# A change to a kernel

A Trainium2 kernel in raw Bass. Each change is traced through the code before it is run; then its result is given, and at the end why.

## The inputs

From the reference program:

~~~python
D_MODEL = 1024
BATCH = 1
SEQ = 2048
DEPTH = 1
DEC_BATCH = 8
DEC_SEQ = 16
PAST_LEN = 512
CHUNK = 64
D_MIX = 2 * D_MODEL
D_SSM = D_MIX // 2
SSD_HEAD_DIM = 64
N_SSD_HEADS = D_SSM // SSD_HEAD_DIM
N_SSD_GROUPS = 2
D_STATE = 128
CONV_W = 4
CONV_DIM = D_SSM + 2 * N_SSD_GROUPS * D_STATE
D_ATT = D_MIX - D_SSM
ATT_HEAD_DIM = 128
N_ATT_HEADS = D_ATT // ATT_HEAD_DIM
N_KV_HEADS = 2
IDX_HEADS = 8
IDX_DIM = 64
TOPK_MAX = 256
Q_BLOCK = 128
ALPHA = (2.0 * DEPTH) ** 0.25
BETA = (8.0 * DEPTH) ** -0.25
LN_EPS = 1e-5
RMS_EPS = 1e-5
SPLITS = (D_SSM,
          CONV_DIM,
          N_SSD_HEADS,
          N_ATT_HEADS * ATT_HEAD_DIM,
          N_KV_HEADS * ATT_HEAD_DIM,
          N_KV_HEADS * ATT_HEAD_DIM,
          D_ATT,
          IDX_HEADS * IDX_DIM,
          IDX_DIM,
          IDX_HEADS)
D_IN = sum(SPLITS)
kernel_name = 'hybrid_ssd_dsa_streaming_step'
F32 = jnp.float32
_drawn_inputs = setup_inputs
def setup_inputs(seed: int = 0) -> dict:
    key = jax.random.key(seed)
    ks = jax.random.split(key, 18)
    nrm = jax.random.normal
    dt0 = jnp.exp(jax.random.uniform(ks[9], (N_SSD_HEADS,), minval=math.log(1e-3), maxval=math.log(1e-1)))
    return {
        'x_prompt': nrm(ks[0], (BATCH, SEQ, D_MODEL), F32),
        'x_sample': nrm(ks[1], (DEC_BATCH, DEC_SEQ, D_MODEL), F32),
        'cache_k': nrm(ks[2], (DEC_BATCH, PAST_LEN, N_KV_HEADS, ATT_HEAD_DIM), F32),
        'cache_v': nrm(ks[3], (DEC_BATCH, PAST_LEN, N_KV_HEADS, ATT_HEAD_DIM), F32),
        'cache_kidx': nrm(ks[4], (DEC_BATCH, PAST_LEN, IDX_DIM), F32),
        'state_ssm': 0.1 * nrm(ks[5], (DEC_BATCH, N_SSD_HEADS, SSD_HEAD_DIM, D_STATE), F32),
        'state_conv': nrm(ks[6], (DEC_BATCH, CONV_W - 1, CONV_DIM), F32),
        'w_in': nrm(ks[7], (D_MODEL, D_IN), F32) * D_MODEL ** -0.5,
        'conv_w': nrm(ks[8], (CONV_W, CONV_DIM), F32) * CONV_W ** -0.5,
        'conv_b': 0.01 * nrm(ks[10], (CONV_DIM,), F32),
        'dt_bias': dt0 + jnp.log(-jnp.expm1(-dt0)),
        'a_log': jnp.log(jax.random.uniform(ks[11], (N_SSD_HEADS,), minval=1.0, maxval=16.0)),
        'd_skip': 1.0 + 0.1 * nrm(ks[12], (N_SSD_HEADS,), F32),
        'ssd_norm_w': 1.0 + 0.1 * nrm(ks[13], (D_SSM,), F32),
        'w_out': nrm(ks[14], (D_MIX, D_MODEL), F32) * (D_MIX ** -0.5) * BETA,
        'ln_g': 1.0 + 0.1 * nrm(ks[15], (D_MODEL,), F32),
        'ln_b': 0.01 * nrm(ks[16], (D_MODEL,), F32),
    }
def setup_inputs(seed=0):
    import zlib
    import numpy as np
    out = dict(_drawn_inputs(seed))
    spreads = {}
    factors = {'conv_b': 3.419, 'd_skip': 2.823, 'ln_b': 5.74}
    for name, (base, spread) in spreads.items():
        noise = np.random.default_rng([zlib.crc32(name.encode()), seed]).standard_normal(out[name].shape)
        drawn = base * np.exp(spread * noise) if base else spread * noise
        out[name] = __import__('jax').numpy.asarray(drawn.astype(out[name].dtype))
    for name, factor in factors.items():
        out[name] = (out[name] * factor).astype(out[name].dtype)
    return out
~~~

## The kernel

This version passes the check below. Parts that the changes do not touch are left out, as marked.

~~~python
from contextlib import ExitStack
import numpy as np
import concourse.bass as bass
from concourse import mybir
from concourse.alu_op_type import AluOpType as ALU
F32 = mybir.dt.float32
BF16 = mybir.dt.bfloat16
I32 = mybir.dt.int32
F32R = mybir.dt.float32r
ACT = mybir.ActivationFunctionType
P = 128
D = 1024
SEQ = 2048
# ... lines 14 to 16 left out
H, HP, NS = 16, 64, 128
DS = H * HP
CONVC = DS + 4 * NS
AH, HD, KVG = 8, 128, 2
IH, ID = 8, 64
TOPK = 256
TOPK_S = (PAST + NT) // 4
LS = PAST + NT
# ... lines 25 to 28 left out
KT = D // P
TILES = SEQ // P
ST = TILES
TOK = SEQ + P
C_ZS, C_XBC, C_DT, C_Q, C_K, C_V, C_ZA, C_QI, C_KI, C_WI = (
    0, 1024, 2560, 2576, 3600, 3856, 4112, 5136, 5648, 5712)
D_IN = 5720
CUTS = [(c, min(512, TOK - c)) for c in range(0, TOK, 512)]
PARTS = [(0, 0), (1, 0), (0, 1)]
SEL0 = TOPK // P
SEL = [ST] + list(range(SEL0, TILES))
def keys_of(t):
    return LS if t == ST else P * (t + 1)
SOFF = {}
# ... lines 43 to 55 left out
CONV_ROWS = NB * 3 + 4 + 1
# ... lines 57 to 73 left out
def wait(eng, sem, value):
    if value > 0:
        eng.wait_ge(sem, value)
SBUF_END = 229344
class Build:
    def __init__(self, nc, ins, outs):
# ... lines 80 to 89 left out
        self.v_p, self.v_s = (a.rearrange("b s g d -> (b s) (g d)") for a in (self.v_p, self.v_s))
        self.ki_p, self.ki_s = self.ki_p.rearrange("b s d -> (b s) d"), self.ki_s.rearrange("b s d -> (b s) d")
        self.featT = nc.dram_tensor("featT", [22, P, TOK], F32).ap()
        self.gate_s = nc.dram_tensor("gate_s", [TOK, DS], F32).ap()
        self.gate_a = nc.dram_tensor("gate_a", [TOK, DS], F32).ap()
        self.x_conv = nc.dram_tensor("x_conv", [DS // P, P, TOK], F32).ap()
        self.y_ssd = nc.dram_tensor("y_ssd", [TOK, DS], F32).ap()
        self.x_parts = nc.dram_tensor("x_parts", [2, P, KT, TOK], F32).ap()
        self.y_att = nc.dram_tensor("y_att", [TOK, DS], F32).ap()
    def mask(self, t):
        m = self.S[:, 0:(SALL + 1) // 2].bitcast(BF16)
        return m[:, SOFF[t]:SOFF[t] + keys_of(t)]
    def map(self, stage, offset):
        nc, at = self.nc, [offset]
        def place(name, shape, dt=F32):
            n = int(np.prod(shape[1:])) * (2 if dt in (BF16, mybir.dt.int16) else 4)
            t = nc.alloc_sbuf_tensor_at(f"{stage}_{name}", shape, dt, offset=self.base + at[0])
            at[0] += -(-n // 32) * 32
            assert self.base + at[0] <= SBUF_END, (stage, name, at[0])
            place.end = at[0]
            return t
        return place
    def x_tile(self, t):
        return self.x_s if t == ST else self.x_p[t * P:(t + 1) * P, :]
    def w_cols(self, c, n):
        return self.w_rows[:, :, c:c + n]
def semaphores(nc, ctx):
    def sem(name):
        s = ctx.enter_context(nc.semaphore(name))
        ctx.callback(nc.gpsimd.sem_clear, s)
        return s
    return sem
def stage_index_proj(nc, b):
    with ExitStack() as ctx:
        sem = semaphores(nc, ctx)
# ... lines 125 to 147 stand in the diff
                sp.dma_start(b.ident[:, :], b.ins["c_ident"]).then_inc(c_in, 16)
                def load(t):
                    wait(sp, x_turned, t - 2)
# ... lines 151 to 159 stand in the diff
            def _(pool):
                def store_keys(j):
                    n = len(tiles_of[j])
                    pool.wait_ge(ki_out, j + 1)
                    if j == NC - 1:
                        pool.dma_start(b.ki_s, kst[:, j % 2, 0, :]).then_inc(ki_st[j % 2], 16)
                    else:
                        pool.dma_start(b.ki_p[j * 512:(j + 1) * 512, :].rearrange("(n p) d -> p n d", p=P),
# ... lines 168 to 186 stand in the diff
                    wait(pe, dw_out, j)
                    for i, t in enumerate(tiles_of[j]):
# ... lines 189 to 210 stand in the diff
                        if n >= 3:
                            fq = n - 3 - (n - 3) // 5
                            if (n - 3) % 5 < 4:
                                pe.wait_ge(q_hi, 2 * (fq + 1))
                                pe.wait_ge(q_lo, 2 * (fq + 1))
# ... lines 216 to 243 stand in the diff
                        if f < 4:
                            for r in range(2):
                                rows = slice(r * ID, (r + 1) * ID)
                                cp(b.qs[rows, 2 * f + r, c0:c0 + w], PS[rows, 4 + n % 3, 0:w]).then_inc(q_hi, 1)
                        else:
                            cp(kdw[0:NR, c0:c0 + w], PS[0:NR, 4 + n % 3, 0:w]).then_inc(k_raw, 1)
                            act.wait_ge(k_raw, c + 1)
# ... lines 251 to 259 stand in the diff
                    n = len(tiles_of[j])
# ... lines 261 to 290 stand in the diff
                dve.wait_ge(dw_out, NC + 1)
def stage_scores(nc, b):
    with ExitStack() as ctx:
        sem = semaphores(nc, ctx)
        PS, S = b.PS, b.S
        m = b.map("scores", b.par_end)
        relu = m("relu", [P, 4, 512])
        kiS = m("kiS", [P, 2, NB, LS], F32R)
        qpad = m("qpad", [P, 2, NB, P], F32R)
        kc = S[:, SALL - 2048:SALL].rearrange("p (n c) -> p n c", c=ID)
        rows = relu[0:CONV_ROWS, 0:3, :].rearrange("p n c -> p (n c)")
        rows_in, par_turned, par_out = sem("rows_in"), sem("par_turned"), sem("par_out")
        kc_in, kc_turned, kc_hi, kc_lo = sem("kc_in"), sem("kc_turned"), sem("kc_hi"), sem("kc_lo")
        pad_zero, pad_done, new_done = sem("pad_zero"), sem("pad_done"), sem("new_done")
        sim_ready, relu_done, acc_done = sem("sim_ready"), sem("relu_done"), sem("acc_done")
        items = [(t, c, w) for t in SEL for c, w in even_pieces(keys_of(t))]
        n_s = IH * len(even_pieces(LS))
        units = [(item, h, len(items[i:i + 2])) for i in range(0, len(items), 2)
                 for h in range(IH) for item in items[i:i + 2]]
        with nc.Block() as block:
            @block.sync
            def _(sp):
                sp.dma_start(kc, b.cache_kidx.rearrange("b (k p) d -> p (b k) d", p=P)).then_inc(kc_in, 16)
                sp.dma_start(rows[0:NB * 3, :], b.ins["state_conv"].rearrange("b j c -> (b j) c")
                             ).then_inc(rows_in, 16)
                sp.dma_start(rows[NB * 3:NB * 3 + 4, :], b.ins["conv_w"]).then_inc(rows_in, 16)
                sp.dma_start(rows[NB * 3 + 4:, :], b.ins["conv_b"].unsqueeze(0)).then_inc(rows_in, 16)
            @block.tensor
            def _(pe):
                pe.wait_ge(kc_in, 16)
                for s in range(NB):
                    wait(pe, kc_lo, s - 1)
                    for i in range(4):
                        last = nc.tensor.transpose(PS[0:ID, s % 2, i * P:(i + 1) * P], kc[:, 4 * s + i, :],
                                                   b.ident[:, :])
                    last.then_inc(kc_turned, 1)
                pe.wait_ge(rows_in, 48)
                for f in range(CONVC // P):
                    last = nc.tensor.transpose(PS[:, 7, f * CONV_ROWS:(f + 1) * CONV_ROWS],
                                               rows[:, f * P:(f + 1) * P], b.ident[0:CONV_ROWS, 0:CONV_ROWS])
# ... lines 331 to 334 left out
                for n, ((t, c0, w), h, _) in enumerate(units):
                    wait(pe, relu_done, n - 7)
                    out = PS[:, n % 8, 0:w]
                    if t == ST:
                        pe.wait_ge(pad_done, n + 1)
                        for s in range(NB):
                            for part in range(2):
                                last = nc.tensor.matmul(out, qpad[:, n % 2, s, :], kiS[:, part, s, c0:c0 + w],
                                                        start=(s == 0 and part == 0),
                                                        stop=(s == NB - 1 and part == 1))
                    else:
                        for part in range(2):
                            last = nc.tensor.matmul(out, b.qs[:, h, t * P:(t + 1) * P], b.ks[:, part, c0:c0 + w],
                                                    start=(part == 0), stop=(part == 1))
                    last.then_inc(sim_ready, 1)
            @block.scalar
            def _(act):
                for s in range(NB):
                    act.wait_ge(kc_turned, s + 1)
                    for r in range(2):
                        last = nc.scalar.copy(kiS[r * ID:(r + 1) * ID, 0, s, 0:PAST], PS[0:ID, s % 2, :])
# ... lines 356 to 359 left out
                for n, ((t, c0, w), h, _) in enumerate(units):
                    act.wait_ge(sim_ready, n + 1)
                    wait(act, acc_done, n - 3)
                    nc.scalar.activation(relu[:, n % 4, 0:w], PS[:, n % 8, 0:w], ACT.Relu, scale=ID ** -0.5
                                         ).then_inc(relu_done, 1)
            @block.vector
            def _(dve):
                v = nc.vector
                for part in range(2):
                    v.tensor_copy(kiS[:, part, :, PAST:LS], b.ks[:, part, SEQ:TOK].rearrange("p (b t) -> p b t", b=NB)
                                  ).then_inc(new_done, 1)
                for s in range(NB):
                    dve.wait_ge(kc_hi, s + 1)
                    for r in range(2):
                        last = v.tensor_tensor(kiS[r * ID:(r + 1) * ID, 1, s, 0:PAST], PS[0:ID, s % 2, :],
                                               kiS[0:ID, 0, s, 0:PAST], ALU.subtract)
                    last.then_inc(kc_lo, 1)
                for n, ((t, c0, w), h, turns) in enumerate(units):
# ... lines 378 to 387 left out
                for t in range(SEL0, TILES):
                    end = SOFF[t] + keys_of(t)
                    v.memset(S[0:CHUNK, end - CHUNK:end], FLOOR)
            @block.gpsimd
            def _(pool):
                nc.gpsimd.memset(qpad[:].bitcast(F32), 0.0).then_inc(pad_zero, 1)
                pool.wait_ge(pad_zero, 1)
                for n in range(n_s):
                    if n >= 2:
                        pool.wait_ge(sim_ready, n - 1)
                    for s in range(NB):
                        last = nc.gpsimd.tensor_copy(qpad[:, n % 2, s, s * NT:(s + 1) * NT],
                                                     b.qs[:, units[n][1], SEQ + s * NT:SEQ + (s + 1) * NT])
                    last.then_inc(pad_done, 1)
def stage_project(nc, b):
    with ExitStack() as ctx:
        sem = semaphores(nc, ctx)
        PS, S = b.PS, b.S
        m = b.map("project", b.work)
        HALF = [(0, 9), (9, TILES + 1)]
        HW = 9 * P
        xp = [m("xh3", [P, KT, HW], F32R), m("xl3", [P, KT, HW], F32R)]
        raw = m("raw3", [P, 2, 4, 2 * P])
        wp = [m("wh3", [P, 2, KT, 2 * P], F32R), m("wl3", [P, 2, KT, 2 * P], F32R)]
# ... lines 412 to 426 left out
        raw_in = [sem("raw_in0"), sem("raw_in1")]
        w_hi, w_lo = sem("w_hi"), sem("w_lo")
        x_in = [sem(f"x_in{i}") for i in range(3)]
        proj, proj_out = sem("proj"), sem("proj_out")
        st_out = [nc.alloc_semaphore(name=f"st_out{i}") for i in range(4)]
# ... lines 432 to 440 left out
        cols = fcols + tcols
# ... lines 442 to 462 left out
        with nc.Block() as block:
            @block.sync
            def _(sp):
                def load_x(hf, cuts):
                    t0, t1 = HALF[hf]
                    for k, (c0, w) in enumerate(even_pieces((t1 - t0) * P)):
                        if k not in cuts:
                            continue
                        if hf:
                            sp.wait_ge(proj, used[NBLK // 2 - 2] + (c0 + w) // P)
                        for i in range(2):
                            sp.dma_start(xp[i][:, :, c0:c0 + w].bitcast(F32),
                                         b.x_parts[i, :, :, t0 * P + c0:t0 * P + c0 + w]).then_inc(x_in[k], 16)
# ... lines 476 to 484 left out
                for dst, src in ((dtb, "dt_bias"), (aneg, "a_log")):
                    sp.dma_start(dst[:, :], b.ins[src].partition_broadcast(P)).then_inc(dt_in, 16)
                for blk in range(NBLK):
# ... lines 488 to 502 left out
                    for kh in range(2):
                        wait(sp, w_lo, 2 * blk + kh - 1)
                        sp.dma_start(raw[:, kh], b.w_rows[:, 4 * kh:4 * kh + 4, cols[blk % len(cols)]:
                                                          cols[blk % len(cols)] + 2 * P]).then_inc(raw_in[kh], 16)
# ... lines 507 to 511 left out
            def _(pe):
                r = 0
                for blk in range(NBLK):
                    hf, n = blk // len(cols), blk % len(cols)
                    pe.wait_ge(w_hi, 2 * blk + 2)
                    pe.wait_ge(w_lo, 2 * blk + 2)
                    while r < used[blk]:
                        _, _, kind, i, c0, w = outs[r]
                        wait(pe, proj_out, r - 7)
                        if n == 0 and i == 0:
                            k = r - (used[blk - 1] if blk else 0)
                            pe.wait_ge(x_in[k], 32 * (hf + 1))
# ... lines 524 to 533 left out
                        last.then_inc(proj, 1)
                        r += 1
            @block.scalar
            def _(act):
                def high(blk):
                    if blk < NBLK:
                        if blk >= 2:
                            act.wait_ge(proj, used[blk - 2])
                        for kh in range(2):
                            act.wait_ge(raw_in[kh], 16 * (blk + 1))
                            nc.scalar.copy(wp[0][:, blk % 2, 4 * kh:4 * kh + 4, :], raw[:, kh]).then_inc(w_hi, 1)
# ... lines 545 to 547 left out
                for blk in range(NBLK):
# ... lines 549 to 557 left out
                    while r < used[blk]:
                        _, n, kind, i, c0, w = outs[r]
                        act.wait_ge(proj, r + 1)
                        wait(act, st_out[r % 4], 16 * (r // 4))
                        dst, src = st[:, r % 4, 0:w], PS[:, r % 8, 0:w]
# ... lines 563 to 570 left out
            def _(pool):
                def low(blk):
                    if blk < NBLK:
                        for kh in range(2):
                            pool.wait_ge(w_hi, 2 * blk + kh + 1)
                            nc.gpsimd.tensor_tensor(wp[1][:, blk % 2, 4 * kh:4 * kh + 4, :], raw[:, kh],
                                                    wp[0][:, blk % 2, 4 * kh:4 * kh + 4, :], ALU.subtract
                                                    ).then_inc(w_lo, 1)
# ... lines 579 to 590 left out
            def _(dve):
# ... lines 592 to 638 left out
                v.tensor_tensor(room[:, :], want[:, :], above[:, :], ALU.subtract).then_inc(sel, 1)
# ... lines 640 to 666 left out
                v.tensor_tensor(dt, dt, dtb[:, :].unsqueeze(1).to_broadcast([P, NTL, H]), ALU.add).then_inc(pre_v, 1)
# ... lines 668 to 687 left out
def stage_conv(nc, b):
    with ExitStack() as ctx:
        sem = semaphores(nc, ctx)
        sb = b.map("conv", b.free)
        PS = b.PS
# ... lines 693 to 700 left out
        tok_in, x_in = [sem("tok_in0"), sem("tok_in1")], [sem(f"x_in{i}") for i in range(3)]
# ... lines 702 to 705 left out
        with nc.Block() as block:
            @block.sync
            def _(sp):
# ... lines 709 to 713 left out
                def load_x(f):
                    wait(sp, turned, 5 * (f - 2))
                    sp.dma_start(x[:, f % 3, :], b.x_conv[f]).then_inc(x_in[f % 3], 16)
# ... lines 717 to 725 left out
                for i in range(NF // 4):
                    sp.wait_ge(l_out, i + 1)
                    cols = slice(512 * i, 512 * (i + 1))
                    sp.dma_start(b.conv_p.rearrange("b j c -> (b j) c")[:, cols], ends[i][0:3, :]).then_inc(l_st, 16)
                    sp.dma_start(b.conv_s.rearrange("b j c -> (b j) c")[:, cols], ends[i][3:27, :]).then_inc(l_st, 16)
# ... lines 731 to 748 left out
            def _(act):
                def rows_out(f):
                    for j, (t0, n) in enumerate(GRP):
                        act.wait_ge(turned, 5 * f + j + 1)
                        nc.scalar.copy(b.xtok[:, t0:t0 + n, f * P:(f + 1) * P],
                                       PS[:, 1 + j, 0:n * P].rearrange("p (n c) -> p n c", c=P)).then_inc(turned_out, 1)
# ... lines 755 to 757 left out
                for f in range(XF):
                    act.wait_ge(x_in[f % 3], 16 * (f // 3 + 1))
# ... lines 760 to 779 left out
def stage_ssd(nc, b):
    with ExitStack() as ctx:
        sem = semaphores(nc, ctx)
        sb = b.map("ssd", b.free)
        PS = b.PS
# ... lines 785 to 807 left out
        c_in, sn_in = sem("c_in"), sem("sn_in")
# ... lines 809 to 826 left out
        with nc.Block() as block:
            @block.sync
            def _(sp):
                for dst, src in ((upto, "c_upto"), (all_, "c_all"), (later, "c_later"), (seq, "c_seq")):
                    sp.dma_start(dst[:], b.ins[src]).then_inc(c_in, 16)
                sp.dma_start(dsk[:, :], b.ins["d_skip"].partition_broadcast(P)).then_inc(c_in, 16)
# ... lines 833 to 857 left out
            def _(pe):
                mm = nc.tensor.matmul
                pe.wait_ge(c_in, 16 * 5)
                def head(t):
                    v, cols = int(t == ST), slice(t * P, (t + 1) * P)
# ... lines 863 to 885 left out
                for t in range(NTL):
                    cols = slice(t * P, (t + 1) * P)
# ... lines 888 to 1008 left out
            def _(dve):
                v = nc.vector
                dve.wait_ge(c_in, 16 * 5)
                v.memset(b.eps[:, :], EPS)
                v.memset(St[:, :], 0.0).then_inc(s_new, 1)
                def cums(t):
                    dve.wait_ge(head_ready, t + 1)
                    wait(dve, ex_ready, t - 2)
                    v.tensor_copy(e3[:, t % 3, H:3 * H], PS[:, 6, 0:2 * H]).then_inc(cum_in, 1)
# ... lines 1018 to 1041 left out
                for t in range(NTL):
# ... lines 1043 to 1055 left out
                    v.tensor_tensor(heads(y[:, :]), heads(PS[:, 4:6, :].rearrange("p a c -> p (a c)")),
                                    bc(ex[:, t % 3, H:2 * H], HP), ALU.mult).then_inc(yo_used, 1)
# ... lines 1058 to 1085 left out
            def _(pool):
                gp = nc.gpsimd
                pool.wait_ge(c_in, 16 * 5)
# ... lines 1089 to 1129 left out
def stage_attend(nc, b):
    with ExitStack() as ctx:
        sem = semaphores(nc, ctx)
        PS = b.PS
# ... lines 1134 to 1150 left out
        c_in, c_zero, c_cast = sem("c_in"), sem("c_zero"), sem("c_cast")
        kv_in, kv_hi, kv_lo = [sem(f"kv_in{j}") for j in range(TILES // 4)], sem("kv_hi"), sem("kv_lo")
        q_in, q_hi, q_lo = sem("q_in"), sem("q_hi"), sem("q_lo")
# ... lines 1154 to 1204 left out
        with nc.Block() as block:
            @block.sync
            def _(sp):
# ... lines 1208 to 1216 left out
                sp.dma_start(lg[0:3, 4, 0:SEQ], b.ins["c_pos"]).then_inc(c_in, 16)
                sp.dma_start(lg[0:3, 5, 0:AH * P], b.ins["c_slope"][:, 0].rearrange("r h c -> r (h c)")
                             ).then_inc(c_in, 16)
                sp.dma_start(lg[:, 5, AH * P:2 * AH * P], b.ins["c_near"].rearrange("p h c -> p (h c)")
                             ).then_inc(c_in, 16)
                def load_q(n):
                    t, g = n // KVG, n % KVG
                    wait(sp, q_lo, n)
                    sp.dma_start(qraw[:], b.featT[12 + GH * g:12 + GH * (g + 1), :, t * P:(t + 1) * P].rearrange(
                        "h p c -> p h c")).then_inc(q_in, 16)
                def rows(a, n):
                    t, g = n // KVG, n % KVG
                    return a[t * P:(t + 1) * P, g * GH * HD:(g + 1) * GH * HD]
                def load_gate(n):
                    wait(sp, att_ready, n - 1)
                    sp.dma_start(za[:, n % 2, :], rows(b.gate_a, n)).then_inc(za_in[n % 2], 16)
# ... lines 1233 to 1240 left out
                for n in range(NU):
# ... lines 1242 to 1244 left out
                    sp.dma_start(rows(b.y_att, n), att[:, n % 2, :]).then_inc(att_st[n % 2], 16)
# ... lines 1246 to 1250 left out
            def _(pool):
                def parts(n):
# ... lines 1253 to 1255 left out
                    nc.gpsimd.tensor_copy(qp[0][:, n % 2], qraw[:]).then_inc(q_hi, 1)
                    pool.wait_ge(q_hi, n + 1)
                    nc.gpsimd.tensor_tensor(qp[1][:, n % 2], qraw[:], qp[0][:, n % 2], ALU.subtract
                                            ).then_inc(q_lo, 1)
# ... lines 1260 to 1269 left out
            def _(pe):
                mm = nc.tensor.matmul
                pe.wait_ge(c_cast, 4)
                def piece(hc, i):
# ... lines 1274 to 1278 left out
                    if j == 0 and i == 0:
                        pe.wait_ge(q_lo, n + 1)
# ... lines 1281 to 1284 left out
                    for e, (d0, dw) in enumerate(pieces(w, 512)):
# ... lines 1286 to 1289 left out
                        end = k0 + dw == keys_of(t)
# ... lines 1291 to 1322 left out
            def _(act):
                cp = nc.scalar.copy
                def keys_values(j):
                    act.wait_ge(kv_in[j], 64)
                    for g in range(KVG):
                        cp(kp[0][:, g, 512 * j:512 * (j + 1)], lg[:, g, 512 * j:512 * (j + 1)]).then_inc(kv_hi, 1)
                    for i in range(2):
                        t = 4 * j + 2 * i
                        cp(vp[0][:, t:t + 2, :], v_raw(j, i)).then_inc(kv_hi, 1)
# ... lines 1332 to 1341 left out
                def block(n, kb):
# ... lines 1343 to 1345 left out
                    cp(pt[0][:, c % 3].rearrange("p h c -> p (h c)"), PS[:, PT_BANK[c % 3], :]).then_inc(pt_hi, 1)
                def out(n):
                    act.wait_ge(o_ready, n + 1)
                    wait(act, b_ready, n)
                    cp(oT[:, :], PS[:, 6, :]).then_inc(o_out, 1)
                schedule(piece, exps, block, nothing, out, nothing)
            @block.vector
            def _(dve):
# ... lines 1354 to 1361 left out
                dve.wait_ge(c_in, 48)
# ... lines 1363 to 1365 left out
                v.tensor_copy(identb[:, :], b.ident[:, :]).then_inc(c_cast, 1)
                dve.wait_ge(c_cast, 4)
                def keys_values(j):
                    for g in range(KVG):
                        cols = slice(512 * j, 512 * (j + 1))
# ... lines 1371 to 1398 left out
                def block(n, kb):
                    c = block0[n] + kb
                    dve.wait_ge(pt_hi, c + 1)
                    v.tensor_tensor(pt[1][:, c % 3].rearrange("p h c -> p (h c)"), PS[:, PT_BANK[c % 3], :],
                                    pt[0][:, c % 3].rearrange("p h c -> p (h c)"), ALU.subtract).then_inc(pt_lo, 1)
# ... lines 1404 to 1414 left out
def stage_attend_sample(nc, b):
    with ExitStack() as ctx:
        sem = semaphores(nc, ctx)
        sb = b.map("sample", b.masks_end)
        PS = b.PS
# ... lines 1420 to 1438 left out
        c_in, c_zero, c_cast = sem("c_in"), sem("c_zero"), sem("c_cast")
        kT_in, q_in, za_in = sem("kT_in"), sem("q_in"), sem("za_in")
        kin_in, v_in = [sem("kin_in0"), sem("kin_in1")], [sem("v_in0"), sem("v_in1")]
        qz, q_hi, q_lo = sem("qz"), sem("q_hi"), sem("q_lo")
        new_hi, new_lo = sem("new_hi"), sem("new_lo")
        k_turned, k_hi, k_lo = sem("k_turned"), sem("k_hi"), sem("k_lo")
# ... lines 1445 to 1450 left out
        NR = (TILES + 2) // 2
# ... lines 1452 to 1454 left out
        with nc.Block() as block:
            @block.sync
            def _(sp):
# ... lines 1458 to 1471 left out
                sp.dma_start(q[:], b.featT[12:20, :, SEQ:TOK].rearrange("h p c -> p h c")).then_inc(q_in, 16)
                shift = SEQ - P - PAST
                sp.dma_start(tab[0:3, 0:LS], b.ins["c_pos"][:, shift:shift + LS]).then_inc(c_in, 16)
                sp.dma_start(tab[0:3, LS:LS + P].rearrange("r (h c) -> r h c", c=NT), b.ins["c_slope"][:, 1, :, 0:NT]
                             ).then_inc(c_in, 16)
                sp.dma_start(tab[:, LS + P:], b.ins["c_near_s"]).then_inc(c_in, 16)
# ... lines 1478 to 1499 left out
                for i in range(2):
                    sp.wait_ge(kr_st[i], 16 * len(range(i, NR, 2)))
                sp.wait_ge(att_st, 16 * AH)
            @block.tensor
            def _(pe):
                mm = nc.tensor.matmul
                def turn_keys(s):
                    pe.wait_ge(kin_in[s % 2], 16 * (s // 2 + 1))
                    for g in range(KVG):
                        wait(pe, k_lo, KVG * (s - 1) + g + 1)
# ... lines 1510 to 1513 left out
                def logits(s):
                    pe.wait_ge(k_lo, KVG * (s + 1))
                    wait(pe, p_ready, s)
                    for i, (c0, w) in enumerate(cuts):
# ... lines 1518 to 1523 left out
                        end = c0 + w == LS
# ... lines 1525 to 1545 left out
                def rows(j):
# ... lines 1547 to 1554 left out
                pe.wait_ge(q_lo, KVG)
# ... lines 1556 to 1567 left out
            def _(act):
                cp = nc.scalar.copy
                def keys_high(s):
                    for g in range(KVG):
                        act.wait_ge(k_turned, KVG * s + g + 1)
                        cp(kp[0][:, g, s, 0:PAST], PS[:, g, :]).then_inc(k_hi, 1)
                def values_high(s):
                    act.wait_ge(v_in[s % 2], 32 * (s // 2 + 1))
                    wait(act, o_ready, s - 1)
                    cp(vp[0][:, s % 2], vraw[:, s % 2]).then_inc(v_hi, 1)
                def row_out(j):
# ... lines 1579 to 1581 left out
                    cp(krow[:, j % 2, 0:w], PS[:, 7, 0:w]).then_inc(kr_out, 1)
# ... lines 1583 to 1588 left out
                for s in range(NB):
# ... lines 1590 to 1597 left out
                    cp(pt[0][:, :], PS[:, 4:6, :].rearrange("p a c -> p (a c)")[:, 0:LP]).then_inc(pt_hi, 1)
# ... lines 1599 to 1602 left out
            def _(dve):
# ... lines 1604 to 1608 left out
                v.tensor_copy(identb[:, :], b.ident[:, :]).then_inc(c_cast, 1)
# ... lines 1610 to 1612 left out
                dve.wait_ge(c_in, 48)
# ... lines 1614 to 1617 left out
                def keys_low(s):
                    for g in range(KVG):
                        dve.wait_ge(k_hi, KVG * s + g + 1)
                        v.tensor_tensor(kp[1][:, g, s, 0:PAST], PS[:, g, :], kp[0][:, g, s, 0:PAST], ALU.subtract
                                        ).then_inc(k_lo, 1)
# ... lines 1623 to 1627 left out
                for g in range(KVG):
                    dve.wait_ge(new_hi, g + 1)
                    v.tensor_tensor(kp[1][:, g, :, PAST:LS], kT[:, g, SEQ:].rearrange("p (b t) -> p b t", b=NB),
                                    kp[0][:, g, :, PAST:LS], ALU.subtract).then_inc(new_lo, 1)
                values_low(0)
                for s in range(NB):
# ... lines 1634 to 1643 left out
                    v.tensor_tensor(pt[1][:, :], PS[:, 4:6, :].rearrange("p a c -> p (a c)")[:, 0:LP], pt[0][:, :],
                                    ALU.subtract).then_inc(pt_lo, 1)
# ... lines 1646 to 1659 left out
            def _(pool):
# ... lines 1661 to 1664 left out
                def part(x, g):
# ... lines 1666 to 1668 left out
                for g in range(KVG):
                    nc.gpsimd.tensor_copy(part(0, g), group(g)).then_inc(q_hi, 1)
# ... lines 1671 to 1673 left out
def stage_out(nc, b):
    with ExitStack() as ctx:
        sem = semaphores(nc, ctx)
        m = b.map("out", b.dw_at)
        PS = b.PS
        NTL = TILES + 1
        NK = 2 * DS // P
        wp = [m("wh", [P, NK, D], F32R), m("wl", [P, NK, D], F32R)]
# ... lines 1682 to 1690 left out
        c_in = sem("c_in")
        w_in = [sem("w_in0"), sem("w_in1")]
        w_hi, w_lo = sem("w_hi"), sem("w_lo")
        mix_in, x_in = [sem(f"mix_in{i}") for i in range(3)], [sem(f"x_in{i}") for i in range(3)]
        nw_turned, nw_out = sem("nw_turned"), sem("nw_out")
        turned, m_hi, m_lo = sem("turned"), sem("m_hi"), sem("m_lo")
        proj, hsum, ln, rstd_ready, y_ready = sem("proj"), sem("hsum"), sem("ln"), sem("rstd_ready"), sem("y_ready")
# ... lines 1698 to 1701 left out
        with nc.Block() as block:
            @block.sync
            def _(sp):
# ... lines 1705 to 1708 left out
                def load(t):
                    rows = slice(t * P, (t + 1) * P)
# ... lines 1711 to 1722 left out
                for t in range(NTL):
# ... lines 1724 to 1726 left out
                    dst = b.y_s if t == ST else b.y_p[t * P:(t + 1) * P, :]
# ... lines 1728 to 1731 left out
            def _(pe):
# ... lines 1733 to 1736 left out
                def turn(t):
                    pe.wait_ge(mix_in[t % 3], 32 * (t // 3 + 1))
                    for j in range(4):
                        wait(pe, m_lo, 4 * (t - 1) + j + 1)
                        for i in range(4):
                            k = 4 * j + i
                            last = nc.tensor.transpose(PS[:, j, i * P:(i + 1) * P], mix[:, t % 3, k * P:(k + 1) * P],
                                                       b.ident[:, :])
                        last.then_inc(turned, 1)
# ... lines 1746 to 1802 left out
            def _(dve):
# ... lines 1804 to 1825 left out
                for t in range(NTL):
# ... lines 1827 to 1830 left out
                    for d in range(2):
                        dve.wait_ge(proj, 2 * t + d + 1)
                        cols = slice(d * 512, (d + 1) * 512)
# ... lines 1834 to 1851 left out
        b.PS = ctx.enter_context(nc.psum_tensor("PS", [P, 8, 512], F32))
        keep = b.map("all", 0)
        b.ident = keep("ident", [P, P])
# ... lines 1855 to 1860 left out
        b.S = keep("S", [P, SALL])
# ... lines 1862 to 1869 left out
        b.qs = m("qs", [P, IH, TOK], F32R)
        b.ks = m("ks", [P, 2, TOK], F32R)
# ... lines 1872 to 1922 left out
~~~

## The check

Each version is built for the chip and then run in the instruction-level simulator with its race detector on. The run must end, and the outputs must be finite and agree with the reference within bounds. A version can fail by a data race, a semaphore race, a deadlock, NaN or inf, wrong values, a read of memory that it has not written, or a refusal by the build. The simulator fills memory that was never written with NaN and refuses most reads of bytes that still belong to an earlier tile.

## Change 1, to the kernel above

~~~diff
--- before.py
+++ after.py
@@ -125,23 +125,27 @@
         PS = b.PS
         NW = 4 * P + ID + H + IH
         m = b.map("index_proj", b.after_q)
-        raw = m("raw", [P, KT, NW])
         wp = [m("wh", [P, KT, NW], F32R), m("wl", [P, KT, NW], F32R)]
         xin = m("xin", [P, 3, D])
-        xp = [m("xh", [P, KT, 512], F32R), m("xl", [P, KT, 512], F32R)]
         kdw = m("kdw", [P, TOK])
         kst = m("kst", [P, 2, 4, ID])
+        first = m.end
+        xp = [[m(f"x{part}{i}", [P, KT, 512], F32R) for i in range(2)] for part in "hl"]
+        raw = b.map("index_raw", first + 2 * KT * 512 * 4)("raw", [P, KT, NW])
+        xp = [[xp[0][0], xp[1][0]], [xp[0][1], xp[1][1]]]
         NR = ID + H + IH
-        c_in, raw_in, w_hi, w_lo = sem("c_in"), sem("raw_in"), sem("w_hi"), sem("w_lo")
+        c_in, raw_in, w_hi, w_lo = sem("c_in"), [sem("raw_in0"), sem("raw_in1")], sem("w_hi"), sem("w_lo")
         x_in = [sem(f"x_in{i}") for i in range(3)]
         x_turned, x_hi, x_lo = sem("x_turned"), sem("x_hi"), sem("x_lo")
-        x_st = nc.alloc_semaphore(name="x_st")
+        x_st = [nc.alloc_semaphore(name=f"x_st{i}") for i in range(2)]
         proj, q_hi, q_lo = sem("proj"), sem("q_hi"), sem("q_lo")
         k_raw, k_hi, k_lo = sem("k_raw"), sem("k_hi"), sem("k_lo")
         rows_turned, ki_out, dw_out = sem("rows_turned"), sem("ki_out"), sem("dw_out")
         ki_st = [nc.alloc_semaphore(name=f"ki_st{i}") for i in range(2)]
-        tiles_of = [range(c0 // P, (c0 + w) // P) for c0, w in CUTS]
+        tiles_of = [list(range(c0 // P, (c0 + w) // P)) for c0, w in CUTS]
         NC = len(CUTS)
+        def beside(c, f):
+            return tiles_of[c + 1][f:f + 1] if c + 1 < NC and f < 4 else []
         with nc.Block() as block:
             @block.sync
             def _(sp):
@@ -151,9 +155,11 @@
                     sp.dma_start(xin[:, t % 3, :], b.x_tile(t)).then_inc(x_in[t % 3], 16)
                 for t in range(3):
                     load(t)
-                for dst, c, n in ((0, C_QI, 4 * P), (4 * P, C_KI, ID), (4 * P + ID, C_DT, H),
-                                  (4 * P + ID + H, C_WI, IH)):
-                    sp.dma_start(raw[:, :, dst:dst + n], b.w_cols(c, n)).then_inc(raw_in, 16)
+                for half in range(2):
+                    ks = slice(4 * half, 4 * half + 4)
+                    for dst, c, n in ((0, C_QI, 4 * P), (4 * P, C_KI, ID), (4 * P + ID, C_DT, H),
+                                      (4 * P + ID + H, C_WI, IH)):
+                        sp.dma_start(raw[:, ks, dst:dst + n], b.w_cols(c, n)[:, ks, :]).then_inc(raw_in[half], 16)
                 for t in range(3, TILES + 1):
                     load(t)
             @block.gpsimd
@@ -168,19 +174,31 @@
                                        kst[:, j % 2, 0:n, :]).then_inc(ki_st[j % 2], 16)
                 for c, (c0, w) in enumerate(CUTS):
                     pool.wait_ge(x_hi, tiles_of[c][-1] + 1)
-                    pool.dma_start(b.x_parts[0, :, :, c0:c0 + w], xp[0][:, :, 0:w].bitcast(F32)).then_inc(x_st, 16)
+                    pool.dma_start(b.x_parts[0, :, :, c0:c0 + w], xp[c % 2][0][:, :, 0:w].bitcast(F32)
+                                   ).then_inc(x_st[c % 2], 16)
                     pool.wait_ge(x_lo, tiles_of[c][-1] + 1)
-                    pool.dma_start(b.x_parts[1, :, :, c0:c0 + w], xp[1][:, :, 0:w].bitcast(F32)).then_inc(x_st, 16)
+                    pool.dma_start(b.x_parts[1, :, :, c0:c0 + w], xp[c % 2][1][:, :, 0:w].bitcast(F32)
+                                   ).then_inc(x_st[c % 2], 16)
                     if c:
                         store_keys(c - 1)
                 store_keys(NC - 1)
-                pool.wait_ge(x_st, 32 * NC)
+                for i in range(2):
+                    pool.wait_ge(x_st[i], 32 * len(range(i, NC, 2)))
                 pool.wait_ge(ki_st[0], 48)
                 pool.wait_ge(ki_st[1], 32)
             @block.tensor
             def _(pe):
                 mm = nc.tensor.matmul
                 pe.wait_ge(c_in, 16)
+                def turn(t):
+                    s = t % 2
+                    pe.wait_ge(x_in[t % 3], 16 * (t // 3 + 1))
+                    wait(pe, x_hi, t - 1)
+                    wait(pe, x_lo, t - 1)
+                    for k in range(KT):
+                        last = nc.tensor.transpose(PS[:, 2 * s + k // 4, (k % 4) * P:(k % 4 + 1) * P],
+                                                   xin[:, t % 3, k * P:(k + 1) * P], b.ident[:, :])
+                    last.then_inc(x_turned, 1)
                 def rows_back(j):
                     pe.wait_ge(k_raw, j + 1)
                     wait(pe, ki_out, j)
@@ -189,22 +207,11 @@
                         last = nc.tensor.transpose(PS[:, 7, i * NR:(i + 1) * NR], kdw[0:NR, t * P:(t + 1) * P],
                                                    b.ident[0:NR, 0:NR])
                     last.then_inc(rows_turned, 1)
+                for t in tiles_of[0]:
+                    turn(t)
                 for c, (c0, w) in enumerate(CUTS):
-                    for i, t in enumerate(tiles_of[c]):
-                        s = t % 2
-                        pe.wait_ge(x_in[t % 3], 16 * (t // 3 + 1))
-                        wait(pe, x_hi, t - 1)
-                        wait(pe, x_lo, t - 1)
-                        for k in range(KT):
-                            last = nc.tensor.transpose(PS[:, 2 * s + k // 4, (k % 4) * P:(k % 4 + 1) * P],
-                                                       xin[:, t % 3, k * P:(k + 1) * P], b.ident[:, :])
-                        last.then_inc(x_turned, 1)
-                    if c:
-                        rows_back(c - 1)
                     pe.wait_ge(x_lo, tiles_of[c][-1] + 1)
                     pe.wait_ge(x_hi, tiles_of[c][-1] + 1)
-                    pe.wait_ge(w_hi, 1)
-                    pe.wait_ge(w_lo, 1)
                     for f in range(5):
                         n = 5 * c + f
                         mcols = P if f < 4 else NR
@@ -216,28 +223,40 @@
                             else:
                                 pe.wait_ge(k_raw, (n - 3) // 5 + 1)
                         for k in range(KT):
+                            if n == 0 and k % 4 == 0:
+                                pe.wait_ge(w_hi, k // 4 + 1)
+                                pe.wait_ge(w_lo, k // 4 + 1)
                             for i, (wi_, xi) in enumerate(PARTS):
                                 last = mm(PS[0:mcols, 4 + n % 3, 0:w], wp[wi_][:, k, f * P:f * P + mcols],
-                                          xp[xi][:, k, 0:w], start=(k == 0 and i == 0), stop=(k == KT - 1 and i == 2))
+                                          xp[c % 2][xi][:, k, 0:w], start=(k == 0 and i == 0),
+                                          stop=(k == KT - 1 and i == 2))
                         last.then_inc(proj, 1)
+                        for t in beside(c, f):
+                            turn(t)
+                        if c and f == 1:
+                            rows_back(c - 1)
                 rows_back(NC - 1)
             @block.scalar
             def _(act):
                 cp = nc.scalar.copy
                 def x_high(t):
+                    c = t // 4
                     act.wait_ge(x_turned, t + 1)
-                    if t % 4 == 0 and t:
-                        act.wait_ge(proj, 5 * (t // 4))
-                        act.wait_ge(x_st, 32 * (t // 4))
+                    if t % 4 == 0 and c == 1:
+                        act.wait_ge(w_lo, 2)
+                    if t % 4 == 0 and c >= 2:
+                        act.wait_ge(proj, 5 * (c - 1))
+                        act.wait_ge(x_st[c % 2], 32 * (c // 2))
                     for j in range(2):
-                        last = cp(xp[0][:, 4 * j:4 * j + 4, (t % 4) * P:(t % 4 + 1) * P],
+                        last = cp(xp[c % 2][0][:, 4 * j:4 * j + 4, (t % 4) * P:(t % 4 + 1) * P],
                                   PS[:, 2 * (t % 2) + j, :].rearrange("p (k c) -> p k c", c=P))
                     last.then_inc(x_hi, 1)
-                act.wait_ge(raw_in, 64)
-                cp(wp[0][:], raw[:]).then_inc(w_hi, 1)
+                for t in tiles_of[0]:
+                    x_high(t)
+                for half in range(2):
+                    act.wait_ge(raw_in[half], 64)
+                    cp(wp[0][:, 4 * half:4 * half + 4, :], raw[:, 4 * half:4 * half + 4, :]).then_inc(w_hi, 1)
                 for c, (c0, w) in enumerate(CUTS):
-                    for t in tiles_of[c]:
-                        x_high(t)
                     for f in range(5):
                         n = 5 * c + f
                         act.wait_ge(proj, n + 1)
@@ -251,9 +270,20 @@
                             for r in range(2):
                                 last = cp(b.ks[r * ID:(r + 1) * ID, 0, c0:c0 + w], kdw[0:ID, c0:c0 + w])
                             last.then_inc(k_hi, 1)
+                        for t in beside(c, f):
+                            x_high(t)
             @block.vector
             def _(dve):
                 v = nc.vector
+                def x_low(t):
+                    dve.wait_ge(x_hi, t + 1)
+                    cols = slice((t % 4) * P, (t % 4 + 1) * P)
+                    hi, lo = xp[t // 4 % 2]
+                    for j in range(2):
+                        last = v.tensor_tensor(lo[:, 4 * j:4 * j + 4, cols],
+                                               PS[:, 2 * (t % 2) + j, :].rearrange("p (k c) -> p k c", c=P),
+                                               hi[:, 4 * j:4 * j + 4, cols], ALU.subtract)
+                    last.then_inc(x_lo, 1)
                 def rows_out(j):
                     dve.wait_ge(rows_turned, j + 1)
                     wait(dve, ki_st[j % 2], 16 * (j // 2))
@@ -261,30 +291,30 @@
                     src = PS[:, 7, 0:n * NR].rearrange("p (n c) -> p n c", c=NR)
                     v.tensor_copy(kst[:, j % 2, 0:n, :], src[:, :, 0:ID]).then_inc(ki_out, 1)
                     v.tensor_copy(b.dw[:, tiles_of[j][0]:tiles_of[j][-1] + 1, :], src[:, :, ID:NR]).then_inc(dw_out, 1)
-                dve.wait_ge(w_hi, 1)
-                v.tensor_tensor(wp[1][:], raw[:], wp[0][:], ALU.subtract).then_inc(w_lo, 1)
+                for t in tiles_of[0]:
+                    x_low(t)
+                for half in range(2):
+                    ks = slice(4 * half, 4 * half + 4)
+                    dve.wait_ge(w_hi, half + 1)
+                    v.tensor_tensor(wp[1][:, ks, :], raw[:, ks, :], wp[0][:, ks, :], ALU.subtract).then_inc(w_lo, 1)
                 for c, (c0, w) in enumerate(CUTS):
-                    for t in tiles_of[c]:
-                        dve.wait_ge(x_hi, t + 1)
-                        cols = slice((t % 4) * P, (t % 4 + 1) * P)
-                        for j in range(2):
-                            last = v.tensor_tensor(xp[1][:, 4 * j:4 * j + 4, cols],
-                                                   PS[:, 2 * (t % 2) + j, :].rearrange("p (k c) -> p k c", c=P),
-                                                   xp[0][:, 4 * j:4 * j + 4, cols], ALU.subtract)
-                        last.then_inc(x_lo, 1)
-                    if c:
-                        rows_out(c - 1)
-                    for f in range(4):
-                        for r in range(2):
-                            rows, other = slice(r * ID, (r + 1) * ID), slice((1 - r) * ID, (2 - r) * ID)
-                            dve.wait_ge(q_hi, 2 * (4 * c + f) + r + 1)
-                            v.tensor_tensor(b.qs[other, 2 * f + r, c0:c0 + w], PS[rows, 4 + (5 * c + f) % 3, 0:w],
-                                            b.qs[rows, 2 * f + r, c0:c0 + w], ALU.subtract).then_inc(q_lo, 1)
-                    dve.wait_ge(k_hi, c + 1)
-                    for r in range(2):
-                        last = v.tensor_tensor(b.ks[r * ID:(r + 1) * ID, 1, c0:c0 + w], kdw[0:ID, c0:c0 + w],
-                                               b.ks[0:ID, 0, c0:c0 + w], ALU.subtract)
-                    last.then_inc(k_lo, 1)
+                    for f in range(5):
+                        if f < 4:
+                            for r in range(2):
+                                rows, other = slice(r * ID, (r + 1) * ID), slice((1 - r) * ID, (2 - r) * ID)
+                                dve.wait_ge(q_hi, 2 * (4 * c + f) + r + 1)
+                                v.tensor_tensor(b.qs[other, 2 * f + r, c0:c0 + w], PS[rows, 4 + (5 * c + f) % 3, 0:w],
+                                                b.qs[rows, 2 * f + r, c0:c0 + w], ALU.subtract).then_inc(q_lo, 1)
+                        else:
+                            dve.wait_ge(k_hi, c + 1)
+                            for r in range(2):
+                                last = v.tensor_tensor(b.ks[r * ID:(r + 1) * ID, 1, c0:c0 + w], kdw[0:ID, c0:c0 + w],
+                                                       b.ks[0:ID, 0, c0:c0 + w], ALU.subtract)
+                            last.then_inc(k_lo, 1)
+                        for t in beside(c, f):
+                            x_low(t)
+                        if c and f == 1:
+                            rows_out(c - 1)
                 rows_out(NC - 1)
                 dve.wait_ge(dw_out, NC)
                 v.tensor_scalar(b.wi[:, :, :], b.dw[:, :, H:], IH ** -0.5, None, ALU.mult).then_inc(dw_out, 1)
~~~

### Trace

1. The hunks in order.
   - Placement: `raw` leaves the running map. `xh`/`xl` become four [P, 8, 512] buffers, `raw` gets its own map at `first + 2 * KT * 512 * 4`, and `xp` is regrouped per chunk parity.
   - Semaphores: `raw_in` and `x_st` each become two. `tiles_of` becomes lists and `beside` is added.
   - Sync: the weight load becomes eight DMAs in two k-halves.
   - Pool: parity buffers and `x_st[c % 2]`.
   - Tensor: `turn(t)`, chunk 0 turned first, later tiles beside the matmuls, `w_hi`/`w_lo` waits per half, `rows_back` after f == 1.
   - Scalar: `x_high` on parity buffers, chunk 0 first, then the two weight halves.
   - Vector: `x_low` likewise, chunk 0 before `w_lo`, and `rows_out` after f == 1.

2. Placement in bytes. `place.end = at[0]` starts from the map's offset, so `first` is relative to `self.base`, as the argument of `b.map` is.
   - Each x buffer takes 8·512·4 = 16384 bytes per partition.
   - In `[[m(f"x{part}{i}", ...) for i in range(2)] for part in "hl"]` the part is the outer loop, so the order of placement is xh0, xh1, xl0, xl1.
   - They stand at first + 0, + 16384, + 32768 and + 49152.
   - `raw` stands at first + 32768. NW = 512+64+16+8 = 600, so it takes 8·600·4 = 19200 bytes and ends at first + 51968.
   - So `raw` covers all of xl0 and 2816 bytes of xl1, and no byte of xh0 or xh1.
   - The regrouping `[[xp[0][0], xp[1][0]], [xp[0][1], xp[1][1]]]` moves references, not addresses. Chunk parity 0 is (xh0, xl0) and parity 1 is (xh1, xl1).

3. Question: is xl0 written before `raw` has been consumed?
   - Vector begins with `for t in tiles_of[0]: x_low(t)`. With t // 4 % 2 = 0, `hi, lo = xp[t // 4 % 2]` gives lo = xl0.
   - x_low(0) writes xl0[:, 0:4, 0:128] and then [:, 4:8, 0:128], so within xl0 it writes byte ranges 0–511, 2048–2559 and so on.
   - `raw[:, 0, :]` is bytes 0–2399 of the same place.
   - The writers of `raw` are Sync's eight DMAs, issued after load(0..2) with no wait of their own.
   - x_low(0) waits only on `x_hi` >= 1. Scalar's x_high(0) waits on `x_turned` >= 1, and Tensor's turn(0) on `c_in` and `x_in[0]` >= 16. None of these counts the weight DMAs' `raw_in`.
   - For t = 3, turn(3) needs `x_in[0]` at 32, and load(3) stands after the raw DMAs in issue order.
   - So the raw writes and the x_low writes for tiles 0 to 2 touch common bytes with nothing ordering them.

4. Question: could the guards close it? Scalar has `if t % 4 == 0 and c == 1: act.wait_ge(w_lo, 2)`. That stands before x_high(4), the first write of xh1, and through `x_hi` it also orders x_low(4) into xl1 after the last read of `raw`. So it closes the 2816-byte overlap with xl1 only. For c == 0 no branch applies. The split reads of `raw` (`cp(wp[0][:, 4 * half:...], raw...)` on Scalar and the subtraction on Vector) come after `raw_in[half]`, which orders them with the DMAs and does nothing for the x_low writes. The overlap with xl0 stays open.

5. Result of that overlap when the engines run. Vector writes low parts into xl0 while weights may be landing. Either the DMA overwrites them, spoiling the chunk 0 low operand, or x_low overwrites weights, spoiling `wp`. Even in program order on Vector, x_low(0..3) precedes the subtraction that reads `raw`.

6. Would the build refuse the placement instead? `alloc_sbuf_tensor_at` takes an explicit offset. The untouched code places stage maps at chosen offsets over others, and the only printed check is `assert self.base + at[0] <= SBUF_END`. Growth is four x buffers in place of two and `raw`: 65536 − 32768 − 19200 = 13568 bytes. `b.after_q` lies in omitted lines, so the total cannot be formed.

7. Double-buffer reuse. For c = 2, x_high(8) waits `proj` >= 5, the end of chunk 0's matmuls, and `x_st[0]` >= 32, both of its stores. For c = 3, `proj` >= 10 and `x_st[1]` >= 32. For c = 4, `proj` >= 15 and `x_st[0]` >= 64. Vector writes only after `x_hi`, so it inherits these waits. The final counts are 96 and 64, three and two chunks. This holds.

8. PSUM and ordering of the turns. Tiles use banks 0–3 by parity, matmuls 4–6, row turns 7. turn(t) waits for `x_hi` and `x_lo` at t − 1, so tile t − 2 has left those banks. beside(3, 0) gives [16] and beside(4, f) nothing, so all 17 tiles are turned once in order.

9. Deadlock by trips. Tensor turns 0..3, Scalar x_high(0..3), Vector x_low(0..3), then the weight halves, then matmul n = 0 with its per-half waits. After f = 0 Tensor runs turn(4), and Scalar's x_high(4) follows its evacuation and `w_lo` >= 2, which Vector has already reached. At c = 1, f = 1, rows_back(0) needs `k_raw` >= 1, given at c = 0, f = 4, and rows_out(0) follows on Vector. No cycle appears.

10. Weighing: reuse, banks and progress hold. The overlap of `raw` with xl0 exists on every schedule, and no wait orders the weight DMAs against x_low's first three tiles. Wrong values would follow as well, but the race detector meets the unordered writes first. The forecast is a data race in SBUF.

Verdict before the run: it fails with a data race (chance of passing: 4 in 100).

### Result

The version failed with a data race.

~~~text
RaceCondition: Single-core race (core 0)
WRITE(index_proj_xl0_66) without proper synchronization with prior op WRITE(index_raw_raw_68) that updates raw_in0 to 16, but this WRITE only waited on raw_in0 >= 0. The prior op is SDMA packets on HWDGE queue of SP (qSPDynamicHW) engines 0,1,2,3,4,5,6,7,8,9,10,11,12,13,14,15 (#4 on engine 0).
Prior Instruction I-76 :  SP DMACopy out=[dt.float32@index_raw_raw_68_set:[[4800, 128], [600, 4], [1, 512]]] in=[dt.float32@in_w_in_set+5136:[[5720, 128], [732160, 4], [1, 512]]] queue=qSPDynamicHW mode=Copy oob_is_err=True cce_op=AluOpType.bypass single_packet=False ant_dge_precooked=True  update:S[raw_in0]+=16
Current Instruction I-1170 : DVE TensorTensor wait:S[x_hi]>=1 out=[dt.float32r@index_proj_xl0_66_set:[[4096, 128], [512, 4], [1, 128]]] in=[dt.float32@PS_set:[[4096, 128], [1, 512]], dt.float32r@index_proj_xh0_64_set:[[4096, 128], [512, 4], [1, 128]]] op=AluOpType.subtract 
  Fil
~~~

## Trying a fix

Step 3 found it: I-76 is the first weight DMA into `raw` (`raw_in0`), I-1170 is x_low(0) writing xl0 after only `x_hi` >= 1. A repair must put `raw` over parity 1, which the `w_lo` >= 2 guard covers. The message is cut at its end.

~~~diff
--- before.py
+++ after.py
@@ -131,7 +131,6 @@
         kst = m("kst", [P, 2, 4, ID])
         first = m.end
-        xp = [[m(f"x{part}{i}", [P, KT, 512], F32R) for i in range(2)] for part in "hl"]
+        xp = [[m(f"x{part}{i}", [P, KT, 512], F32R) for part in "hl"] for i in range(2)]
         raw = b.map("index_raw", first + 2 * KT * 512 * 4)("raw", [P, KT, NW])
-        xp = [[xp[0][0], xp[1][0]], [xp[0][1], xp[1][1]]]
         NR = ID + H + IH
         c_in, raw_in, w_hi, w_lo = sem("c_in"), [sem("raw_in0"), sem("raw_in1")], sem("w_hi"), sem("w_lo")
~~~

The order becomes xh0, xl0, xh1, xl1, so `raw` at `first` + 32768 covers xh1 and 2816 bytes of xl1. Their first writes follow x_high(4)'s wait for `w_lo` >= 2, which follows the DMAs and both engines' reads. The space total is unchanged, and each xp[parity] is already a high and low pair. The remaining risk is a second fault hidden by the first; reuse counts, banks and progress show none. Chance of passing: 90 in 100.

The patched version failed with a data race.

~~~text
RaceCondition: Single-core race (core 0)
WRITE(index_proj_xl1_67) without proper synchronization with prior op READ(index_qs_57) which is DVE instruction #11, but this WRITE is only synchronized with DVE instructions through #10.
Prior Instruction I-1186 : DVE TensorTensor wait:S[q_hi]>=1 out=[dt.float32r@index_qs_57_set+1114112:[[17408, 64], [1, 512]]] in=[dt.float32@PS_set+2048:[[4096, 64], [1, 512]], dt.float32r@index_qs_57_set:[[17408, 64], [1, 512]]] op=AluOpType.subtract  update:S[q_lo]++1
Current Instruction I-1191 : DVE TensorTensor out=[dt.float32r@index_proj_xl1_67_set+2048:[[4096, 128], [512, 4], [1, 128]]] in=[dt.float32@PS_set+512:[[4096, 128], [1, 512]], dt.float32r@index_proj_xh1_66_set+2048:[[4096, 128], [512, 4], [1, 128]]] op=AluOpType.subtract  update:S[x_lo]++1
~~~

### A second try, on top of the first

The first fault is gone; a second, hidden one shows. I-1186 is the chunk 0 subtraction reading `b.qs[0:64, 0, 0:512]`; I-1191 is x_low(4)'s second half, writing `xl1`. They share bytes, so the map now runs into `qs`. Counted from `b.after_q`, `wp`, `xin`, `kdw` and `kst` take 61440 bytes and four x buffers 65536: the end is 126976, where it was 113408. `xl1` starts at 110592, so its upper part stands past the old end. The placement of `qs` is left out, but this collision puts it likely below 126976. A wait would not help, since `qs` must survive. A repair has to give back 13568 bytes. Chunks of 384 columns, local to this stage, keep both parities and take 49152, ending at 110592. The last chunk then holds tiles 15 and 16, so its keys need two stores.

~~~diff
--- before.py
+++ after.py
@@ -131,6 +131,6 @@
         kst = m("kst", [P, 2, 4, ID])
         first = m.end
-        xp = [[m(f"x{part}{i}", [P, KT, 512], F32R) for part in "hl"] for i in range(2)]
-        raw = b.map("index_raw", first + 2 * KT * 512 * 4)("raw", [P, KT, NW])
+        xp = [[m(f"x{part}{i}", [P, KT, 384], F32R) for part in "hl"] for i in range(2)]
+        raw = b.map("index_raw", first + 2 * KT * 384 * 4)("raw", [P, KT, NW])
         NR = ID + H + IH
         c_in, raw_in, w_hi, w_lo = sem("c_in"), [sem("raw_in0"), sem("raw_in1")], sem("w_hi"), sem("w_lo")
@@ -142,4 +142,5 @@
         rows_turned, ki_out, dw_out = sem("rows_turned"), sem("ki_out"), sem("dw_out")
         ki_st = [nc.alloc_semaphore(name=f"ki_st{i}") for i in range(2)]
+        CUTS = [(c, min(384, TOK - c)) for c in range(0, TOK, 384)]
         tiles_of = [list(range(c0 // P, (c0 + w) // P)) for c0, w in CUTS]
         NC = len(CUTS)
@@ -168,8 +169,8 @@
                     pool.wait_ge(ki_out, j + 1)
                     if j == NC - 1:
-                        pool.dma_start(b.ki_s, kst[:, j % 2, 0, :]).then_inc(ki_st[j % 2], 16)
-                    else:
-                        pool.dma_start(b.ki_p[j * 512:(j + 1) * 512, :].rearrange("(n p) d -> p n d", p=P),
-                                       kst[:, j % 2, 0:n, :]).then_inc(ki_st[j % 2], 16)
+                        n -= 1
+                        pool.dma_start(b.ki_s, kst[:, j % 2, n, :]).then_inc(ki_st[j % 2], 16)
+                    pool.dma_start(b.ki_p[j * 384:j * 384 + n * P, :].rearrange("(n p) d -> p n d", p=P),
+                                   kst[:, j % 2, 0:n, :]).then_inc(ki_st[j % 2], 16)
                 for c, (c0, w) in enumerate(CUTS):
                     pool.wait_ge(x_hi, tiles_of[c][-1] + 1)
@@ -185,5 +186,5 @@
                     pool.wait_ge(x_st[i], 32 * len(range(i, NC, 2)))
                 pool.wait_ge(ki_st[0], 48)
-                pool.wait_ge(ki_st[1], 32)
+                pool.wait_ge(ki_st[1], 64)
             @block.tensor
             def _(pe):
@@ -240,13 +241,13 @@
                 cp = nc.scalar.copy
                 def x_high(t):
-                    c = t // 4
+                    c = t // 3
                     act.wait_ge(x_turned, t + 1)
-                    if t % 4 == 0 and c == 1:
+                    if t % 3 == 0 and c == 1:
                         act.wait_ge(w_lo, 2)
-                    if t % 4 == 0 and c >= 2:
+                    if t % 3 == 0 and c >= 2:
                         act.wait_ge(proj, 5 * (c - 1))
                         act.wait_ge(x_st[c % 2], 32 * (c // 2))
                     for j in range(2):
-                        last = cp(xp[c % 2][0][:, 4 * j:4 * j + 4, (t % 4) * P:(t % 4 + 1) * P],
+                        last = cp(xp[c % 2][0][:, 4 * j:4 * j + 4, (t % 3) * P:(t % 3 + 1) * P],
                                   PS[:, 2 * (t % 2) + j, :].rearrange("p (k c) -> p k c", c=P))
                     last.then_inc(x_hi, 1)
@@ -277,6 +278,6 @@
                 def x_low(t):
                     dve.wait_ge(x_hi, t + 1)
-                    cols = slice((t % 4) * P, (t % 4 + 1) * P)
-                    hi, lo = xp[t // 4 % 2]
+                    cols = slice((t % 3) * P, (t % 3 + 1) * P)
+                    hi, lo = xp[t // 3 % 2]
                     for j in range(2):
                         last = v.tensor_tensor(lo[:, 4 * j:4 * j + 4, cols],
~~~

The map now ends 2816 bytes below the old end, and `raw` at `first` + 24576 still lies only in parity 1, behind `w_lo` >= 2. New risk is in the counts: six chunks give three x stores per parity, `ki_st[0]` ends at 48 and `ki_st[1]` at 64. Reuse waits are by chunk and keep their form. A slip at the uneven last chunk, or a dependence on 512 columns in another stage, remains possible. Chance of passing: 84 in 100.

The patched version passed the check.

The pass confirms both faults gone in the check; the patched version was not run on a chip. The patch cures them and keeps both parities. It gives up 512-column chunks: five become six. No hunk of the second try was tested alone. "A repair has to give back 13568 bytes" is too strong: that restores the old end, and the least amount is unknown without the placement of `qs`. "A repair must put `raw` over parity 1" is too strong too: reading `raw` out before x_low(0) writes would also order the first fault. "three x stores per parity" are three pairs.

## Why change 1 failed

The rule comes from the first message: a write to bytes that a DMA also writes must be ordered with it, for example after a wait, direct or through other engines, that counts the DMA in full, or before the DMA is issued. Where the data that the DMA brings is still needed, as in `raw`, a write that comes after the DMA must also come after the data's last read. Before the change `raw` had its own place in the running map, so no write of an x buffer could meet it. The change gave that up and left one guard, `act.wait_ge(w_lo, 2)`, which protects parity 1 alone.

The second message gives a rule of its own: a stage's tiles must overwrite no byte whose value this stage or a later one still needs. `stage_scores` reads `b.qs`, so the range is live and no wait can free it. The old map ended short of it; the grown one did not. Correct placement under `raw` could not cure that, and only a smaller map did.

A chip would be harmed by the first fault: `raw` is still needed by the split and xl0 by the matmuls, so either landing order loses one, and the Trainium skill's DMA page says only the full semaphore count shows the data has landed. The second fault would harm it too: x_low(4) writes over values of `b.qs` that `stage_scores` reads.

The trace in hindsight. Steps 2 and 3 decided the first fault. The 19200 bytes for `raw`, the overlap of 2816 with xl1 and the growth of 13568 in step 6 hold when recounted.

Step 6 stopped at the left-out `b.after_q`. The build did accept the placement, but that did not show that the bytes were free: the second run found the growth standing on `qs`. The printed assert compares only with `SBUF_END`, and step 10 did not carry this open point into its weighing.

The patched version passed with six chunks of 384, so its counts and its grouping of tiles differ from those of steps 7 to 9. The form of the reuse waits, the bank parity and the order of the turns are the same, and they passed there.

To carry over. When a staging buffer is overlaid on double-buffered tiles by a byte offset, expand the allocation order of any nested comprehension into offsets, and check that the tiles under it are the ones whose first write waits for the staging buffer's last read. Then compare the new end of the map with the old one: growth that the build accepts may still stand on a live tensor.
